# A change to a kernel

A Trainium2 kernel in Tile for eight cores. Each change is traced through the code before it is run; then its result is given, and at the end why.

## The inputs

From the reference program:

~~~python
D_MODEL = 1024
BATCH = 1
SEQ = 1024
DEPTH = 1
HEAD_DIM = 64
BLK = 128
NSA_HEADS = 4
NSA_CMP_LEN = 32
NSA_CMP_STRIDE = 16
NSA_CMP_HIDDEN = 256
NSA_SEL_BLK = 64
NSA_N_SEL = 16
NSA_N_LOCAL = 2
NSA_WINDOW = 512
SWA_HEADS = 8
SWA_KV_HEADS = 2
SWA_WINDOW = 128
SB_HEADS = 4
N_BUCKETS = 32
T5_MAX_DISTANCE = 4096
N_BIAS_HEADS = NSA_HEADS + SWA_HEADS
MIX_WIDTH = (NSA_HEADS + SWA_HEADS + SB_HEADS) * HEAD_DIM
D_FF = ((8 * D_MODEL // 3 + 255) // 256) * 256
IN_SPLITS = (NSA_HEADS * HEAD_DIM,
             HEAD_DIM, HEAD_DIM,
             HEAD_DIM, HEAD_DIM,
             HEAD_DIM, HEAD_DIM,
             3 * NSA_HEADS,
             SWA_HEADS * HEAD_DIM, SWA_KV_HEADS * HEAD_DIM, SWA_KV_HEADS * HEAD_DIM,
             SB_HEADS * HEAD_DIM, SB_HEADS * HEAD_DIM, SB_HEADS * HEAD_DIM)
IN_WIDTH = sum(IN_SPLITS)
RMS_EPS = 1e-6
FORCE_SCORE = 1e6
kernel_name = 'hybrid_nsa_swa_stickbreaking_block'
_drawn_inputs = setup_float32
def setup_float32(seed: int = 0) -> dict:
    key = jax.random.key(0)
    ks = jax.random.split(key, 18)
    nrm = lambda k, shape, sc: jax.random.normal(k, shape, jnp.float32) * sc
    gain = lambda k, shape: 1.0 + 0.05 * jax.random.normal(k, shape, jnp.float32)
    L = NSA_CMP_LEN
    return {
        'x': nrm(ks[0], (BATCH, SEQ, D_MODEL), 1.0),
        'rel_bias': nrm(ks[1], (N_BUCKETS, N_BIAS_HEADS), 0.2),
        'ln_attn_pre': gain(ks[2], (DEPTH, D_MODEL)),
        'w_in': nrm(ks[3], (DEPTH, D_MODEL, IN_WIDTH), D_MODEL ** -0.5),
        'nsa_cmp_pos': nrm(ks[4], (DEPTH, 2, L, HEAD_DIM), 0.2),
        'nsa_phi_w1': nrm(ks[5], (DEPTH, 2, L * HEAD_DIM, NSA_CMP_HIDDEN), (L * HEAD_DIM) ** -0.5),
        'nsa_phi_b1': nrm(ks[6], (DEPTH, 2, NSA_CMP_HIDDEN), 0.02),
        'nsa_phi_w2': nrm(ks[7], (DEPTH, 2, NSA_CMP_HIDDEN, HEAD_DIM), NSA_CMP_HIDDEN ** -0.5),
        'swa_sinks': nrm(ks[8], (DEPTH, SWA_HEADS), 0.5),
        'grp_norm_g': gain(ks[9], (DEPTH, MIX_WIDTH)),
        'w_out': nrm(ks[10], (DEPTH, MIX_WIDTH, D_MODEL), MIX_WIDTH ** -0.5),
        'ln_attn_post': gain(ks[11], (DEPTH, D_MODEL)),
        'ln_ffn_pre': gain(ks[12], (DEPTH, D_MODEL)),
        'ffn_w_gate': nrm(ks[13], (DEPTH, D_MODEL, D_FF), D_MODEL ** -0.5),
        'ffn_w_up': nrm(ks[14], (DEPTH, D_MODEL, D_FF), D_MODEL ** -0.5),
        'ffn_w_down': nrm(ks[15], (DEPTH, D_FF, D_MODEL), D_FF ** -0.5),
        'ln_ffn_post': gain(ks[16], (DEPTH, D_MODEL)),
    }
def setup_float32(seed=0):
    import zlib
    import numpy as np
    out = dict(_drawn_inputs(seed))
    spreads = {}
    factors = {'nsa_phi_b1': 4.82, 'swa_sinks': 7.31}
    for name, (base, spread) in spreads.items():
        noise = np.random.default_rng([zlib.crc32(name.encode()), seed]).standard_normal(out[name].shape)
        drawn = base * np.exp(spread * noise) if base else spread * noise
        out[name] = __import__('jax').numpy.asarray(drawn.astype(out[name].dtype))
    for name, factor in factors.items():
        out[name] = (out[name] * factor).astype(out[name].dtype)
    return out
def setup_inputs():
    return {k: jnp.asarray(v).astype(jnp.bfloat16) for k, v in setup_float32(0).items()}
~~~

## The kernel

This version passes the check below. Parts that the changes do not touch are left out, as marked.

~~~python
import contextlib
import numpy as np
import ml_dtypes
from concourse import mybir
import concourse.bass as bass
from concourse.replica_groups import get_cc_xor_peer_info
BF = mybir.dt.bfloat16
F32 = mybir.dt.float32
I32 = mybir.dt.int32
ACTF = mybir.ActivationFunctionType
ALU = mybir.AluOpType
NEG = -1e30
EPS = 1e-6
E30 = float(np.exp(-30.0))
L_LO = 2.0 ** -60
L_HI = 2.0 ** 60
# ... lines 17 to 67 left out
def kernel(tc, ins, outs):
    nc = tc.nc
    out = outs[0]
    groups = [list(range(8))]
    ET = mybir.EngineType
    oh_d = nc.inline_tensor(_onehot(), name="c_onehot")
# ... lines 74 to 77 left out
    with contextlib.ExitStack() as st:
        cp = st.enter_context(tc.sbuf_pool(name="cp", bufs=1))
        bp = st.enter_context(tc.sbuf_pool(name="bp", bufs=1))
        ap = st.enter_context(tc.sbuf_pool(name="ap", bufs=1))
        sp = st.enter_context(tc.sbuf_pool(name="sp", bufs=3))
        pp = st.enter_context(tc.psum_pool(name="pp", bufs=4))
        po = st.enter_context(tc.psum_pool(name="po", bufs=3))
        pm = st.enter_context(tc.psum_pool(name="pm", bufs=1))
        st.enter_context(tc.manual_schedule(engines={ET.PE, ET.Activation, ET.DVE, ET.SP, ET.Pool}))
        def mm(o, lhsT, rhs, start, stop):
            return nc.tensor.matmul(o, lhsT=lhsT, rhs=rhs, start=start, stop=stop, skip_group_check=True)
        def sbank(name, dt=F32, shape=(128, 512)):
            return pp.tile(list(shape), dt, name=name, tag="s")
        def obank(name):
            return po.tile([128, 512], F32, name=name, tag="o")
        def mbank(name, dt=F32, shape=(128, 512)):
            return pm.tile(list(shape), dt, name=name, tag="m")
        V, A, G = nc.vector, nc.scalar, nc.gpsimd
        A.preload_act_table_set("natural_log_exp_and_others")
        pid = nc.sync.partition_id()
        xk = cp.tile([128, 1024], BF, name="xk")
        nc.sync.dma_start(out=xk[:], in_=ins["x"][0][bass.ds(pid * 128, 128), :])
        cst = cp.tile([128, CW], BF, name="cst")
        nc.sync.dma_start(out=cst[:], in_=cst_d[bass.ds(pid, 1), :, :].squeeze(0))
        ident = cst[:, 0:128]
        tri = cst[:, 128:256]
        nones = cst[:, 256:384]
        perm = cst[:, 384:512]
        sel = cst[:, 512:640]
# ... lines 107 to 118 stand in the diff
        def ldwin(a, b):
# ... lines 120 to 125 stand in the diff
        w1 = cp.tile([128, 16, 64], BF, name="w1")
        posr = cp.tile([16, 128], BF, name="posr")
        b1 = cp.tile([64, 1], BF, name="b1")
        w2 = cp.tile([64, 2, 4, 64], BF, name="w2")
        snk = cp.tile([1, 8], BF, name="snk")
        grow2 = cp.tile([16, 128], BF, name="grow2")
        wo = bp.tile([128, 8, 1024], BF, name="wo", offset=0)
        gpost = cp.tile([128, 1024], BF, name="gpost")
        gfpost = cp.tile([128, 1024], BF, name="gfpost")
        V.tensor_copy(rb[32:36, :], oh[32:36, 2304:2320])
        V.tensor_copy(rb[0:32, 0:4], rb[0:32, 4:8])
        orow = cp.tile([1, 128], BF, name="orow")
        G.memset(orow[:], 1.0)
        vsel = cp.tile([1, 256], BF, name="vsel")
        G.memset(vsel[:], 0.0)
        G.memset(vsel[:, 64:192], 1.0)
        ones = cp.tile([128, 128], BF, name="ones")
        G.memset(ones[:], 1.0)
        QN = cp.tile([128, 2, 4, 128], BF, name="QN")
        QS = cp.tile([128, 2, 4, 128], BF, name="QS")
        QB = cp.tile([128, 4, 128], BF, name="QB")
        for q_ in (QN, QS):
            G.memset(q_[64:128, 0], 0.0)
            G.memset(q_[0:64, 1], 0.0)
        G.memset(QB[64:128, 0::2], 0.0)
        G.memset(QB[0:64, 1::2], 0.0)
        VA = ap.tile([128, 8, 4, 128], BF, name="VA", offset=18432)
        G.memset(VA[:, :, 0:3, 64:128], 1.0)
        G.memset(VA[:, :, 3, 0:64], 1.0)
        VC = cp.tile([64, 128], BF, name="VC")
        G.memset(VC[:], 1.0)
        scr = cp.tile([128, 1024], BF, name="scr")
        def rstd(ss, n, name):
            l = sp.tile([128, 1], F32, name=name + "l", tag="rl")
            A.activation(l[:], ss, ACTF.Ln, bias=EPS, scale=1.0 / n)
            r = sp.tile([128, 1], F32, name=name + "r", tag="rr")
            A.activation(r[:], l[:], ACTF.Exp, scale=-0.5)
            return r
        gcol = cp.tile([128, 24], F32, name="gcol")
        def norm_a(x, name):
            ss = sp.tile([128, 1], F32, name=name + "ss", tag="ss")
            A.activation(scr[:], x[:], ACTF.Square, accum_out=ss[:])
            r = rstd(ss[:], 1024, name)
            h = sp.tile([128, 1024], BF, name=name + "h", tag="hn", bufs=1)
            V.tensor_scalar(out=h[:], in0=x[:], scalar1=r[:], scalar2=None, op0=ALU.mult)
            return h
        def norm_b(h, gofs, name):
            hT = cp.tile([128, 8, 128], BF, name=name + "T", tag="hT", bufs=2)
            t = sbank(name + "tp", BF, (128, 1024))
            for k in range(8):
                nc.tensor.transpose(t[:, k * 128:(k + 1) * 128], h[:, k * 128:(k + 1) * 128], ident)
# ... lines 177 to 182 left out
        nc.tensor.transpose(gps[:], grow[:], ident[0:8, 0:8])
        V.tensor_copy(gcol[:, 0:8], gps[:])
        bA = sbank("bA")
        for q in range(16):
            mm(bA[:, q * 16:q * 16 + 16], oh[:, q * 128:q * 128 + 128], rb[:], q == 0, True)
        for q in range(16):
            mm(bA[0:16, 256 + q * 4:260 + q * 4], oh[:, 2048 + q * 16:2064 + q * 16], rb[:, 0:4], False, True)
# ... lines 190 to 193 left out
        hk = norm_b(hk_, 0, "hk")
# ... lines 195 to 200 left out
        nc.sync.dma_start(out=w1[:], in_=ins["nsa_phi_w1"][0, 0].rearrange("(l p) c -> p l c", p=128))
        nc.sync.dma_start(out=posr[:].rearrange("a (l d) -> a l d", l=2), in_=ins["nsa_cmp_pos"][0, 0].rearrange("(a l) d -> a l d", l=2))
        nc.sync.dma_start(out=b1[:], in_=ins["nsa_phi_b1"][0].rearrange("a c -> c a"))
        TA = cp.tile([128, 128, 8], BF, name="TA")
        TB = cp.tile([128, 32, 8], BF, name="TB")
        TC = cp.tile([63, 128, 4], BF, name="TC")
        nc.sync.dma_start(out=TA[:].rearrange("p c h -> p (c h)"),
                          in_=bass.AP(tensor=ebA_d, offset=113 * 8, ap=[[2048, 8], [8, 16], [1, 1024]]))
        nc.sync.dma_start(out=TB[:].rearrange("p c h -> p (c h)"),
                          in_=bass.AP(tensor=ebB_d, offset=113 * 8, ap=[[2048, 8], [8, 16], [1, 256]]))
        nc.sync.dma_start(out=TC[:].rearrange("p c h -> p (c h)"),
                          in_=bass.AP(tensor=ebC_d, offset=0, ap=[[8, 63], [1, 512]]))
        mineA = cp.tile([128, 640], BF, name="mineA")
        mineB = cp.tile([128, 512], BF, name="mineB")
        ka = sbank("ka")
        for k in range(8):
            mm(ka[:, 0:128], win[:, k, 256:384], hk[:, k, :], k == 0, k == 7)
        for g in range(2):
            for k in range(8):
                mm(ka[64 * g:64 * g + 64, 128:256], win[:, k, 384 + 128 * g:448 + 128 * g], hk[:, k, :], k == 0, k == 7)
        va = sbank("va")
        for k in range(8):
            mm(va[:, 0:128], hk[:, k, :], win[:, k, 384:640].rearrange("p (g c) -> p g c", g=2)[:, :, 64:128], k == 0, k == 7)
        V.tensor_copy(mineA[:, 0:256], ka[:, 0:256])
        for k in range(8):
            mm(va[:, 128:256], hk[:, k, :], win[:, k, 1292:1420], k == 0, k == 7)
        A.copy(mineA[:, 384:640], va[:, 0:256])
        for k in range(8):
            mm(ka[:, 256:384], win[:, k, 1164:1292], hk[:, k, :], k == 0, k == 7)
        evA = V.tensor_copy(mineA[:, 256:384], ka[:, 256:384])
        everyA = ap.tile([128, 8, 640], BF, name="everyA", offset=0)
        with tc.collective(replica_groups=groups, shared_outs=[everyA[:]], sems=1) as cc:
            (recv,) = cc.sems
            cc.remote_dma_broadcast_einops(everyA[:], mineA[:], remote_sem=recv, repeat="R p f -> S p R f")
# ... lines 235 to 243 stand in the diff
        nc.sync.dma_start(out=grow2[0:8, :], in_=ins["ln_ffn_pre"][0].rearrange("(k p) -> k p", p=128))
        gg = ins["grp_norm_g"][0]
        nc.sync.dma_start(out=grow2[8:10, :], in_=gg[0:256].rearrange("(k p) -> k p", p=128))
        nc.sync.dma_start(out=grow2[10:14, :].rearrange("t (g c) -> t g c", g=2),
                          in_=gg[256:768].rearrange("(g t c) -> t g c", g=2, t=4))
        nc.sync.dma_start(out=grow2[14:16, :], in_=gg[768:1024].rearrange("(k p) -> k p", p=128))
        hq_ = norm_a(xq, "hq")
        hq = norm_b(hq_, 0, "hq")
        def qproj(n, c0):
            ps = sbank("qp")
            for t in range(n):
                for k in range(8):
                    mm(ps[:, t * 128:(t + 1) * 128], win[:, k, c0 + 128 * t:c0 + 128 * t + 128], hq[:, k, :], k == 0, k == 7)
            return ps[:, 0:n * 128].rearrange("p (a i) -> p a i", a=n)
        def qcopy(b, o, i):
            if b == 0:
                A.mul(o, i, 0.125)
            else:
                V.tensor_scalar(out=o, in0=i, scalar1=0.125, scalar2=None, op0=ALU.mult)
        ps = qproj(2, 0)
        gl = mbank("gl")
        for k in range(8):
            mm(gl[:, 0:12], hq[:, k, :], win[:, k, 640:652], k == 0, k == 7)
        for b in range(2):
            for par in range(2):
                qcopy(b, QN[64 * b:64 * b + 64, b, par::2, :], ps[64 * par:64 * par + 64, :, :])
        gate = cp.tile([128, 12], F32, name="gate")
        A.activation(gate[:], gl[:, 0:12], ACTF.Exp, scale=-1.0)
        V.tensor_scalar(out=gate[:], in0=gate[:], scalar1=1.0, scalar2=None, op0=ALU.add)
# ... lines 273 to 275 left out
        pps = mbank("pps", BF, (128, 16))
        nc.tensor.transpose(pps[:], posr[:], ident[0:16, 0:16])
        posT = cp.tile([128, 16], BF, name="posT")
        V.tensor_copy(posT[:], pps[:])
        pb = mbank("pb")
# ... lines 281 to 283 left out
        V.tensor_tensor(out=cb[:], in0=pb[0:64, 0:1], in1=b1[:], op=ALU.add)
        ncb = cp.tile([64, 1], F32, name="ncb")
        V.tensor_scalar(out=ncb[:], in0=cb[:], scalar1=-1.0, scalar2=None, op0=ALU.mult)
        Gt = cp.tile([64, 3, 4, 128], BF, name="Gt")
        for x in range(3):
            gb = sbank("gb")
            for h in range(4):
                mm(gb[0:64, 128 * h:128 * h + 128], gateb[:, 4 * x + h:4 * x + h + 1].broadcast_to((128, 64)), ident, True, True)
# ... lines 292 to 303 stand in the diff
            mm(s[:], sel, everyA[:, 4 * hf:4 * hf + 4, 0:128], True, True)
            V.tensor_copy(kvd[0:64, hf * 512 + 1:hf * 512 + 513], s[0:64, :])
            A.copy(kvd[64:128, hf * 512:hf * 512 + 512], s[64:128, :])
        hps = mbank("hps")
        for l in range(16):
            rhs = bass.AP(tensor=kvd[:].tensor, offset=kvd[:].offset + 2 * l + 1, ap=[kvd[:].ap[0], [16, 63]])
            mm(hps[0:64, 0:63], w1[:, l, :], rhs, l == 0, l == 15)
        he = cp.tile([64, 63], F32, name="he")
        A.activation(he[:], hps[0:64, 0:63], ACTF.Exp, bias=ncb[:], scale=-1.0)
        V.tensor_scalar(out=he[:], in0=he[:], scalar1=1.0, scalar2=None, op0=ALU.add)
        V.reciprocal(he[:], he[:])
        hh = cp.tile([64, 64], BF, name="hh")
        G.memset(hh[:], 0.0)
        V.scalar_tensor_tensor(out=hh[:, 0:63], in0=hps[0:64, 0:63], scalar=cb[:], in1=he[:], op0=ALU.add, op1=ALU.mult)
        hall = cp.tile([64, 8, 64], BF, name="hall")
        with tc.collective(replica_groups=groups, shared_outs=[hall[:]], sems=1) as cc:
# ... lines 320 to 350 stand in the diff
        nc.sync.dma_start(out=wo[64:128, 2:6, :], in_=wod[512:768].rearrange("(t p) c -> p t c", p=64))
        nc.sync.dma_start(out=wo[:, 6:8, :], in_=wod[768:1024].rearrange("(k p) c -> p k c", p=128))
        nc.sync.dma_start(out=gpost[:], in_=ins["ln_attn_post"][0:1, :].broadcast_to((128, 1024)))
        nc.sync.dma_start(out=gfpost[:], in_=ins["ln_ffn_post"][0:1, :].broadcast_to((128, 1024)))
        wg = cp.tile([128, 8, FF], BF, name="wg")
        wu = cp.tile([128, 8, FF], BF, name="wu")
        wd = cp.tile([128, NFF, 1024], BF, name="wd")
        wgd = ins["ffn_w_gate"][0].rearrange("(k p) c -> p k c", p=128)
        wud = ins["ffn_w_up"][0].rearrange("(k p) c -> p k c", p=128)
        wdd = ins["ffn_w_down"][0].rearrange("(k p) c -> p k c", p=128)
        for (a, b) in ((0, 512), (512, 1024), (1024, 1408)):
            nc.sync.dma_start(out=wg[:, :, a:b], in_=wgd[:, :, a:b])
# ... lines 363 to 377 stand in the diff
            def fin_a(name, lrow, obase, lbase, o):
                lnl = sp.tile([128, 512], F32, name="lnl", tag="ab", bufs=3)
# ... lines 380 to 399 stand in the diff
                    o = banks[f"sw{g}"]
                    b = 64 * g
                    rl = fin_a(f"sw{g}", 64 - b, b, 64 - b, o)
                    V.tensor_tensor(out=mixT[b:b + 64, 2:6, :].rearrange("p a i -> p (a i)"), in0=o[b:b + 64, :], in1=rl[b:b + 64, :], op=ALU.mult)
            def sub_max(dst, key, h0, nh, lo, hi, rows=128):
                if mr is not None:
                    mm(dst, orow[:, 0:rows], mr[key][:, h0:h0 + nh, lo:hi], False, True)
            units = []
            def band_units(tiles, wmax, t0, kb_, vi, name, key):
                state = {}
                def bias_ap(w):
# ... lines 411 to 417 stand in the diff
                        state[js] = []
                        for x, j in enumerate(js):
                            w = min(wmax, W[j])
                            pv = ps[:, off:off + 4 * w].rearrange("p (h i) -> p h i", h=4)
                            mm(pv, perm, bias_ap(w), x == 0, False)
                            mm(pv, KA(1, j), QN[:, kb_, :, 16 * j:16 * j + w], False, True)
# ... lines 424 to 430 stand in the diff
                        for x, (j, off, w) in enumerate(state[js]):
                            mm(ov[:, :, 16 * j:16 * j + w], VA[:, j, vi, :], p[:, off:off + 4 * w].rearrange("p (h i) -> p h i", h=4),
                               first and x == 0, last)
                    return s0, s1
                n = len(tiles)
                for q, js in enumerate(tiles):
                    units.append(unit(js, q == 0, q == n - 1))
# ... lines 438 to 444 stand in the diff
                    ps = sbank("ss")
                    pv = ps[:].rearrange("p (j g h i) -> p j g h i", j=2, g=2, h=4)
                    mm(ps[:], perm, TB[:].rearrange("p c h -> p h c").unsqueeze(1).broadcast_to((128, 2, 8, 32)), True, False)
                    for jj in range(2):
                        j = 2 * jp + jj
                        w = min(32, 128 - 16 * j)
# ... lines 451 to 457 stand in the diff
                        j = 2 * jp + jj
                        w = min(32, 128 - 16 * j)
                        for g in range(2):
                            mm(banks[f"sw{g}"][:].rearrange("p (h i) -> p h i", h=4)[:, :, 16 * j:16 * j + w],
                               VA[:, j, 2 + g, :], pr[:, jj, g, :, 0:w], False, j == 7)
                return s0, s1
# ... lines 464 to 470 stand in the diff
                        V.tensor_copy(kcT[:], kcp[0:64, 0:64])
                        for q in range(4):
                            mm(kcp[0:63, 64:128], hall[:, 4 + q, 0:63], w2[:, 1, q, :], q == 0, q == 3)
                        V.tensor_copy(VC[0:63, 0:64], kcp[0:63, 64:128])
                    ps = sbank("sc")
# ... lines 476 to 494 stand in the diff
                    units[t - 2][1]()
                if t - 4 in fins:
                    fins[t - 4]()
            ts = cp.tile([64, 4, 128], BF, name="ts")
            V.tensor_tensor(out=ts[:].rearrange("p h i -> p (h i)"), in0=tmps[0][:], in1=tmps[1][:], op=ALU.add)
# ... lines 500 to 510 stand in the diff
        SB = {}
        def sb0(t):
            z = sbank("z")
            off = 0
            ent = []
            for x, j in enumerate(sb_tiles[t]):
                w = W[j]
                zv = z[:, off:off + 4 * w].rearrange("p (h i) -> p h i", h=4)
                for h in range(4):
                    mm(zv[:, h, :], everyB[:, j, 128 * (h // 2):128 * (h // 2) + 128], QB[:, h, 16 * j:128], x == 0 and h == 0, False)
                mm(zv[:, :, 0:16], ident, sbm.unsqueeze(1).broadcast_to((128, 4, 16)), False, True)
                ent.append((j, off, w))
                off += 4 * w
            ab = sp.tile([128, 512], F32, name="ab", tag="ab", bufs=3)
# ... lines 525 to 530 stand in the diff
        def sb1(t):
            z, ent, off, s = SB[t]
            mm(z[:, 0:off], tri, s[:], False, False)
            for (j, o, w) in ent:
                sps.append((j, s[:, o:o + 4 * w].rearrange("p (h i) -> p h i", h=4)))
            for (j, o, w) in ent:
                zv = z[:, o:o + 4 * w].rearrange("p (h i) -> p h i", h=4)
                for (j2, s2) in sps:
                    if j2 > j:
                        mm(zv[:, :, 16 * (j2 - j):w], nones, s2, False, False)
            a = sp.tile([128, 512], BF, name="a", tag="P", bufs=4)
            A.activation(a[:, 0:off], z[:, 0:off], ACTF.Exp)
            SB[t] = (a, ent)
        def sb2(t):
            a, ent = SB[t]
            for (j, o, w) in ent:
                av = a[:, o:o + 4 * w].rearrange("p (h i) -> p h i", h=4)
                for h in range(4):
                    b = 64 * (h % 2)
# ... lines 550 to 612 stand in the diff
        sq = ap.tile([128, 8, 128], BF, name="sq", offset=14336)
        rg = cp.tile([128, 3, 128], F32, name="rg")
        rgb = cp.tile([128, 3, 128], BF, name="rgb")
        mixn = ap.tile([128, 8, 128], BF, name="mixn", offset=16384)
        gsp = mbank("gsp")
        GR = [(0, 2), (2, 6), (6, 8)]
        for g, (a, b) in enumerate(GR):
            V.tensor_tensor(out=sq[:, a:b, :], in0=mixT[:, a:b, :], in1=mixT[:, a:b, :], op=ALU.mult)
            for k in range(a, b):
                mm(gsp[:, 128 * g:128 * g + 128], ones[:], sq[:, k, :], k == a, k == b - 1)
            A.activation(rg[:, g, :], gsp[:, 128 * g:128 * g + 128], ACTF.Ln, bias=EPS, scale=1.0 / (128 * (b - a)))
            A.activation(rgb[:, g, :], rg[:, g, :], ACTF.Exp, scale=-0.5)
        y = [sbank("y0"), sbank("y1")]
        for g, (a, b) in enumerate(GR):
            for k in range(a, b):
                V.scalar_tensor_tensor(out=mixn[:, k, :], in0=mixT[:, k, :], scalar=gcol[:, 16 + k:17 + k],
                                       in1=rgb[:, g, :], op0=ALU.mult, op1=ALU.mult)
                for hf in range(2):
                    mm(y[hf][:], mixn[:, k, :], wo[:, k, 512 * hf:512 * hf + 512], k == 0, k == 7)
        def post(ps2, gt, res, dst, name):
            s2 = sp.tile([128, 2], F32, name=name + "s2", tag="s2")
            for hf in range(2):
                A.activation(scr[:, 512 * hf:512 * hf + 512], ps2[hf][:], ACTF.Square, accum_out=s2[:, hf:hf + 1])
            ss = sp.tile([128, 1], F32, name=name + "ss", tag="ss")
            V.tensor_tensor(out=ss[:], in0=s2[:, 0:1], in1=s2[:, 1:2], op=ALU.add)
            r = rstd(ss[:], 1024, name)
            tmp = ap.tile([128, 1024], F32, name=name + "t", offset=10240)
            for hf in range(2):
                c = slice(512 * hf, 512 * hf + 512)
                V.scalar_tensor_tensor(out=tmp[:, c], in0=ps2[hf][:], scalar=r[:], in1=gt[:, c], op0=ALU.mult, op1=ALU.mult)
                V.tensor_tensor(out=dst[:, c], in0=tmp[:, c], in1=res[:, c], op=ALU.add)
        x1 = ap.tile([128, 1024], F32, name="x1", offset=0)
# ... lines 645 to 647 left out
        A.preload_act_table_set("silu_and_others")
        MASKN = 16
        def swap(dst, src, recv):
            for arm in tc.SwitchCoreId([ET.Pool], n=128):
                pi = get_cc_xor_peer_info(arm.logical, 1)
                assert bin(pi.peer_dma_mask).count("1") == MASKN
                cc.remote_dma(dst[:], src[:], remote_sem=recv, pid=pi.peer_pid, routing_id=pi.peer_routing_id,
                              dma_engine_mask=pi.peer_dma_mask)
            cc.wait_inc(recv, MASKN, acquire=[dst[:]])
        h2p = ap.tile([128, 8, 128], BF, name="h2p", offset=4096)
        fr = ap.tile([128, 1024], BF, name="fr", offset=8192)
        pair_cc = tc.collective(replica_groups=groups, stream="pair", shared_outs=[h2p[:], fr[:]], sems=2)
        cc = pair_cc.__enter__()
        swap(h2p, h2, cc.sems[0])
        actT = cp.tile([128, 2, NFF, 128], BF, name="actT", tag="e1")
        def gate_up(src, s, m0, n):
            g_ = sbank("fg")
            u_ = sbank("fu")
            for (ps, w) in ((g_, wg), (u_, wu)):
                for t in range(n):
                    for k in range(8):
                        mm(ps[:, t * 128:(t + 1) * 128], w[:, k, (m0 + t) * 128:(m0 + t + 1) * 128], src[:, k, :], k == 0, k == 7)
            sl = sp.tile([128, 512], BF, name="sl", tag="P", bufs=4)
            A.activation(sl[:, 0:n * 128], g_[:, 0:n * 128], ACTF.Silu)
            V.tensor_tensor(out=actT[:, s, m0:m0 + n, :].rearrange("p a i -> p (a i)"), in0=u_[:, 0:n * 128], in1=sl[:, 0:n * 128], op=ALU.mult)
# ... lines 673 to 675 left out
        A.preload_act_table_set("natural_log_exp_and_others")
# ... lines 677 to 683 left out
        fs = ap.tile([128, 1024], BF, name="fs", offset=6144)
        A.copy(fs[:, 0:512], fp[0][:])
        V.tensor_copy(fs[:, 512:1024], fp[1][:])
        swap(fr, fs, cc.sems[1])
        pair_cc.__exit__(None, None, None)
        f = down(0, False)
        for hf in range(2):
            mm(f[hf][:], ident, fr[:, 512 * hf:512 * hf + 512], False, True)
        x2 = ap.tile([128, 1024], BF, name="x2", offset=18432)
        post(f, gfpost, x1, x2, "p2")
# ... lines 694 to 699 stand in the diff
~~~

## The check

Each version is built for the chip and then run in the instruction-level simulator with its race detector on. The run must end, and the outputs must be finite and agree with the reference within bounds. A version can fail by a data race, a semaphore race, a deadlock, NaN or inf, wrong values, a read of memory that it has not written, or a refusal by the build. The simulator fills memory that was never written with NaN and refuses most reads of bytes that still belong to an earlier tile. Tile gives a tile its slot at its first write; tiles of one tag take their slots in the order in which the code first writes them, while other ready work may be reordered; a deadlock over slots is found when the kernel is built.

## Change 1, to the kernel above

~~~diff
--- before.py
+++ after.py
@@ -107,12 +107,6 @@
         flip63 = cst[0:63, 640:703]
         sbm = cst[:, 704:720]
         emp = cst[0:1, 720:848]
-        rb = cp.tile([36, 16], BF, name="rb")
-        nc.sync.dma_start(out=rb[0:32, 4:16], in_=ins["rel_bias"][:, :])
-        oh = cp.tile([36, 2320], BF, name="oh", tag="e1")
-        nc.sync.dma_start(out=oh[:], in_=oh_d[bass.ds(pid, 1), :, :].squeeze(0))
-        grow = cp.tile([8, 128], BF, name="grow")
-        nc.sync.dma_start(out=grow[:], in_=ins["ln_attn_pre"][0].rearrange("(k p) -> k p", p=128))
         big = bp.tile([128, 8, 2188], BF, name="win", offset=0)
         win = big
         wr = ins["w_in"][0].rearrange("(k p) c -> p k c", p=128)
@@ -120,6 +114,12 @@
             return nc.sync.dma_start(out=win[:, :, a:b], in_=wr[:, :, a:b])
         ldwin(256, 652)
         ldwin(1164, 1420)
+        rb = cp.tile([36, 16], BF, name="rb")
+        nc.sync.dma_start(out=rb[0:32, 4:16], in_=ins["rel_bias"][:, :])
+        oh = cp.tile([36, 2320], BF, name="oh", tag="e1")
+        nc.sync.dma_start(out=oh[:], in_=oh_d[bass.ds(pid, 1), :, :].squeeze(0))
+        grow = cp.tile([8, 128], BF, name="grow")
+        nc.sync.dma_start(out=grow[:], in_=ins["ln_attn_pre"][0].rearrange("(k p) -> k p", p=128))
         xq = cp.tile([128, 1024], BF, name="xq")
         nc.sync.dma_start(out=xq[:].unsqueeze(1), in_=ins["x"][0].rearrange("(i r) d -> i r d", r=8)[:, bass.ds(pid, 1), :])
         ldwin(0, 256)
@@ -235,9 +235,9 @@
             cc.wait_inc(recv, 16, acquire=[everyA[:]])
         def after(dma, ins_):
             tc.add_manual_dep(dma.ins, ins_.ins.name, mybir.DependencyInfo(mybir.DependencyClass.Sync, mybir.DependencyReason.DATA), reason="behind the exchange")
-        d = ldwin(652, 1164)
+        d = ldwin(1676, 2188)
         after(d, evA)
-        ldwin(1676, 2188)
+        ldwin(652, 1164)
         ldwin(1420, 1676)
         nc.sync.dma_start(out=w2[:], in_=ins["nsa_phi_w2"][0].rearrange("v (q p) d -> p v q d", p=64))
         nc.sync.dma_start(out=snk[:], in_=ins["swa_sinks"][:, :])
@@ -292,12 +292,12 @@
             (A.copy if x % 2 == 0 else V.tensor_copy)(Gt[:, x].rearrange("p h i -> p (h i)"), gb[0:64, :])
         er4 = cp.tile([1, 4, 128], BF, name="er4")
         V.tensor_copy(er4[:], emp.unsqueeze(1).broadcast_to((1, 4, 128)))
-        ps = qproj(4, 652)
-        for b in range(2):
-            for par in range(2):
-                qcopy(b, QS[64 * b:64 * b + 64, b, par::2, :], ps[64 * par:64 * par + 64, 2 * b:2 * b + 2, :])
         def KA(t, j):
             return everyA[:, j, t * 128:(t + 1) * 128]
+        for v, (c, o) in enumerate([(384, 0), (448, 0), (512, 0), (576, 64)]):
+            for j2 in range(2):
+                js = slice(4 * j2, 4 * j2 + 4)
+                G.tensor_copy(VA[:, js, v, o:o + 64], everyA[:, js, c:c + 64])
         kvd = cp.tile([128, 1025], BF, name="kvd")
         for hf in range(2):
             s = sbank("cs")
@@ -320,31 +320,6 @@
             (recv,) = cc.sems
             cc.remote_dma_broadcast_einops(hall[:], hh[:], remote_sem=recv, repeat="R p f -> S p R f")
             cc.wait_inc(recv, 16, acquire=[hall[:]])
-        kb = sbank("kb")
-        for t in range(2):
-            for k in range(8):
-                mm(kb[:, t * 128:t * 128 + 128], win[:, k, 1676 + 128 * t:1804 + 128 * t], hk[:, k, :], k == 0, k == 7)
-        V.tensor_copy(mineB[:, 0:256], kb[:, 0:256])
-        vb = sbank("vb")
-        for k in range(8):
-            mm(vb[:, 0:256], hk[:, k, :], win[:, k, 1932:2188], k == 0, k == 7)
-        V.tensor_copy(mineB[:, 256:512], vb[:, 0:256])
-        everyB = ap.tile([128, 8, 512], BF, name="everyB", offset=10240)
-        with tc.collective(replica_groups=groups, shared_outs=[everyB[:]], sems=1) as cc:
-            (recv,) = cc.sems
-            cc.remote_dma_broadcast_einops(everyB[:], mineB[:], remote_sem=recv, repeat="R p f -> S p R f")
-            cc.wait_inc(recv, 16, acquire=[everyB[:]])
-        ps = qproj(2, 1420)
-        for b in range(2):
-            qcopy(b, QB[64 * b:64 * b + 64, b::2, :], ps[64 * b:64 * b + 64])
-        for j2 in range(2):
-            js = slice(4 * j2, 4 * j2 + 4)
-            for v, (c, o) in enumerate([(384, 0), (448, 0), (512, 0), (576, 64)]):
-                G.tensor_copy(VA[:, js, v, o:o + 64], everyA[:, js, c:c + 64])
-        es = cp.tile([1, 8], F32, name="es")
-        A.activation(es[:], snk[:], ACTF.Exp)
-        esr = cp.tile([1, 8, 128], BF, name="esr")
-        V.tensor_copy(esr[:], es[:].unsqueeze(2).broadcast_to((1, 8, 128)))
         wod = ins["w_out"][0]
         nc.sync.dma_start(out=wo[:, 0:2, :], in_=wod[0:256].rearrange("(k p) c -> p k c", p=128))
         nc.sync.dma_start(out=wo[0:64, 2:6, :], in_=wod[256:512].rearrange("(t p) c -> p t c", p=64))
@@ -363,15 +338,51 @@
             nc.sync.dma_start(out=wu[:, :, a:b], in_=wud[:, :, a:b])
         for (a, b) in ((0, 4), (4, 8), (8, 11)):
             nc.sync.dma_start(out=wd[:, a:b, :], in_=wdd[:, a:b, :])
+        everyB = ap.tile([128, 8, 512], BF, name="everyB", offset=10240)
+        def hook_kv2():
+            kb = sbank("kb")
+            for t in range(2):
+                for k in range(8):
+                    mm(kb[:, t * 128:t * 128 + 128], win[:, k, 1676 + 128 * t:1804 + 128 * t], hk[:, k, :], k == 0, k == 7)
+            V.tensor_copy(mineB[:, 0:256], kb[:, 0:256])
+            vb = sbank("vb")
+            for k in range(8):
+                mm(vb[:, 0:256], hk[:, k, :], win[:, k, 1932:2188], k == 0, k == 7)
+            V.tensor_copy(mineB[:, 256:512], vb[:, 0:256])
+            with tc.collective(replica_groups=groups, shared_outs=[everyB[:]], sems=1) as cc:
+                (recv,) = cc.sems
+                cc.remote_dma_broadcast_einops(everyB[:], mineB[:], remote_sem=recv, repeat="R p f -> S p R f")
+                cc.wait_inc(recv, 16, acquire=[everyB[:]])
+        def hook_qs():
+            ps = qproj(4, 652)
+            for b in range(2):
+                for par in range(2):
+                    qcopy(b, QS[64 * b:64 * b + 64, b, par::2, :], ps[64 * par:64 * par + 64, 2 * b:2 * b + 2, :])
+        def hook_qb():
+            ps = qproj(2, 1420)
+            for b in range(2):
+                qcopy(b, QB[64 * b:64 * b + 64, b::2, :], ps[64 * b:64 * b + 64])
+        es = cp.tile([1, 8], F32, name="es")
+        A.activation(es[:], snk[:], ACTF.Exp)
+        esr = cp.tile([1, 8, 128], BF, name="esr")
+        V.tensor_copy(esr[:], es[:].unsqueeze(2).broadcast_to((1, 8, 128)))
         mixT = cp.tile([128, 8, 128], BF, name="mixT")
         W = [128 - 16 * j for j in range(8)]
-        okc = cp.tile([1, 8], F32, name="okc")
+        okc = cp.tile([1, 512], F32, name="okc")
+        G.memset(okc[:], 1.0)
         kcT = cp.tile([64, 64], BF, name="kcT")
-        def attention(mr, check):
+        def attention(mr=None, mrow=None, hooks=None):
             banks = {}
             tmps = {}
-            nok = [0]
-            def softmax_tile(ps, n, rows=128):
+            def softmax_tile(ps, n, rows=128, parts=()):
+                if mrow is not None:
+                    sc = sp.tile([128, 512], F32, name="sc", tag="ab", bufs=3)
+                    A.copy(sc[0:rows, 0:n], ps[0:rows, 0:n])
+                    red = sp.tile([1, 512], F32, name="red", tag="cl", bufs=1)
+                    G.tensor_reduce(out=red[:, 0:n], in_=sc[0:rows, 0:n], axis=mybir.AxisListType.C, op=ALU.max)
+                    for (dst, off, w) in parts:
+                        V.tensor_tensor(out=dst, in0=dst, in1=red[:, off:off + 4 * w].rearrange("p (h i) -> p h i", h=4)[:, :, 0:dst.shape[2]], op=ALU.max)
+                    return None
                 p = sp.tile([128, 512], BF, name="P", tag="P", bufs=4)
                 A.activation(p[0:rows, 0:n], ps[0:rows, 0:n], ACTF.Exp)
                 return p
@@ -380,20 +391,20 @@
                 rl = sp.tile([128, 512], BF, name="rl", tag="rlx", bufs=2)
                 A.activation(lnl[obase:obase + 64, :], o[lbase:lbase + 64, :], ACTF.Ln)
                 A.activation(rl[obase:obase + 64, :], lnl[obase:obase + 64, :], ACTF.Exp, scale=-1.0)
-                if check:
-                    c = nok[0]
-                    nok[0] += 1
-                    cl = sp.tile([128, 512], F32, name="cl", tag="cl", bufs=1)
-                    V.tensor_scalar(out=cl[0:1, :], in0=o[lbase:lbase + 1, :], scalar1=L_LO, scalar2=L_HI, op0=ALU.max, op1=ALU.min)
-                    V.scalar_tensor_tensor(out=cl[32:33, :], in0=cl[0:1, :], scalar=1.0, in1=o[lbase:lbase + 1, :],
-                                           op0=ALU.mult, op1=ALU.is_equal, accum_out=okc[:, c:c + 1])
+                if mr is None:
+                    lc = sp.tile([1, 512], F32, name="lc", tag="lc", bufs=1)
+                    V.tensor_copy(lc[:], o[lbase:lbase + 1, :])
+                    cl = sp.tile([1, 512], F32, name="cl", tag="cl", bufs=1)
+                    for lim, op in ((L_LO, ALU.is_ge), (L_HI, ALU.is_le)):
+                        G.tensor_scalar(out=cl[:], in0=lc[:], scalar1=lim, scalar2=None, op0=op)
+                        G.tensor_tensor(out=okc[:], in0=okc[:], in1=cl[:], op=ALU.mult)
                 return rl
             def fin_nsa(idx, name):
                 o = banks[name]
                 rl = fin_a(name, 64, 0, 64, o)
                 t = cp.tile([64, 512], BF, name=f"nt{idx}", tag=f"nt{idx}")
                 V.tensor_tensor(out=t[:], in0=o[0:64, :], in1=rl[0:64, :], op=ALU.mult)
-                V.tensor_tensor(out=t[:], in0=t[:], in1=Gt[:, idx].rearrange("p h i -> p (h i)"), op=ALU.mult)
+                G.tensor_tensor(out=t[:], in0=t[:], in1=Gt[:, idx].rearrange("p h i -> p (h i)"), op=ALU.mult)
                 tmps[idx] = t
             def fin_swa():
                 for g in range(2):
@@ -411,7 +422,7 @@
                     return TA[:, 0:w, t0:t0 + 4].rearrange("p c h -> p h c")
                 def unit(js, first, last):
                     def s0():
-                        if first:
+                        if first and mrow is None:
                             banks[name] = obank(name)
                         ps = sbank("sn")
                         off = 0
@@ -424,7 +435,7 @@
                             sub_max(pv, key, 0, 4, 16 * j, 16 * j + w)
                             state[js].append((j, off, w))
                             off += 4 * w
-                        state[(js, "p")] = softmax_tile(ps, off)
+                        state[(js, "p")] = softmax_tile(ps, off, 128, mrow and [(mrow[key][:, :, 16 * j:16 * j + w], o_, w) for (j, o_, w) in state[js]])
                     def s1():
                         p = state[(js, "p")]
                         ov = banks[name][:].rearrange("p (h i) -> p h i", h=4)
@@ -438,7 +449,7 @@
             def swa_unit(jp):
                 st_ = {}
                 def s0():
-                    if jp == 0:
+                    if jp == 0 and mrow is None:
                         for g in range(2):
                             banks[f"sw{g}"] = obank(f"osw{g}")
                             mm(banks[f"sw{g}"][:], vsel[:, 128 * g:128 * g + 128], (esr if mr is None else mr["esr"])[:, 4 * g:4 * g + 4, :], True, False)
@@ -451,7 +462,9 @@
                         for g in range(2):
                             mm(pv[:, jj, g, :, 0:w], KA(2, j), QS[:, g, :, 16 * j:16 * j + w], False, True)
                             sub_max(pv[:, jj, g, :, 0:w], "swa", 4 * g, 4, 16 * j, 16 * j + w)
-                    st_["p"] = softmax_tile(ps, 512)
+                    st_["p"] = softmax_tile(ps, 512, 128, mrow and [
+                        (mrow["swa"][:, 4 * g:4 * g + 4, 16 * (2 * jp + jj):min(128, 16 * (2 * jp + jj) + 32)], 256 * jj + 128 * g, 32)
+                        for jj in range(2) for g in range(2)])
                 def s1():
                     pr = st_["p"][:].rearrange("p (j g h i) -> p j g h i", j=2, g=2, h=4)
                     for jj in range(2):
@@ -464,7 +477,7 @@
             def cmp_unit():
                 st_ = {}
                 def s0():
-                    if mr is None:
+                    if mr is None and mrow is None:
                         kcp = mbank("kcp")
                         for q in range(4):
                             mm(kcp[0:64, 0:64], w2[:, 0, q, :], hall[:, q, :], q == 0, q == 3)
@@ -476,19 +489,25 @@
                     mm(ps[0:63, :], flip63, TC[:].rearrange("p c h -> p h c"), True, False)
                     mm(ps[0:63, :], kcT[:, 0:63], QN[0:64, 0, :, :], False, True)
                     sub_max(ps[0:63, :].rearrange("p (h i) -> p h i", h=4), "cmp", 0, 4, 0, 128, 63)
-                    st_["p"] = softmax_tile(ps, 512, 63)
+                    st_["p"] = softmax_tile(ps, 512, 63, mrow and [(mrow["cmp"][:], 0, 128)])
                 def s1():
                     banks["oc"] = oc = obank("oc")
                     mm(oc[:], vsel[:, 0:128], er4[:].rearrange("p h i -> p (h i)"), True, False)
                     mm(oc[:], VC[0:63, :], st_["p"][0:63, :], False, True)
                 return s0, s1
             band_units([(0,), (1, 7), (2, 6), (3, 5), (4,)], 128, 0, 0, 0, "oslc", "slc")
+            band_units([(0, 5), (1, 6), (2, 7), (3,), (4,)], 80, 4, 1, 1, "owin", "win")
             units.extend(swa_unit(jp) for jp in range(4))
-            band_units([(0, 5), (1, 6), (2, 7), (3,), (4,)], 80, 4, 1, 1, "owin", "win")
             units.append(cmp_unit())
-            fins = {4: lambda: fin_nsa(1, "oslc"), 8: fin_swa, 13: lambda: fin_nsa(2, "owin"), 14: lambda: fin_nsa(0, "oc")}
+            fins = {4: lambda: fin_nsa(1, "oslc"), 9: lambda: fin_nsa(2, "owin"), 13: fin_swa, 14: lambda: fin_nsa(0, "oc")}
             n = len(units)
+            if mrow is not None:
+                for s0, _ in units:
+                    s0()
+                return
             for t in range(n + 5):
+                if hooks and t in hooks:
+                    hooks[t]()
                 if t < n:
                     units[t][0]()
                 if 0 <= t - 2 < n:
@@ -500,11 +519,11 @@
             t2 = tmps[2][:].rearrange("p (h i) -> p h i", h=4)
             for par in range(2):
                 V.tensor_tensor(out=mixT[64 * par:64 * par + 64, 0:2, :], in0=ts[:, par::2, :], in1=t2[:, par::2, :], op=ALU.add)
-        attention(None, True)
+        attention(hooks={5: hook_kv2, 10: hook_qs, 14: hook_qb})
         okm = cp.tile([1, 1], F32, name="okm")
-        V.tensor_reduce(out=okm[:], in_=okc[:, 0:5], op=ALU.min, axis=mybir.AxisListType.X)
+        V.tensor_reduce(out=okm[:], in_=okc[:], op=ALU.min, axis=mybir.AxisListType.X)
         badf = cp.tile([1, 1], I32, name="badf")
-        V.tensor_scalar(out=badf[:], in0=okm[:], scalar1=511.5, scalar2=None, op0=ALU.is_lt)
+        V.tensor_scalar(out=badf[:], in0=okm[:], scalar1=0.5, scalar2=None, op0=ALU.is_lt)
         banks_sb = obank("osb")
         sps = []
         sb_tiles = [(7, 6, 5), (4,), (3,), (2,), (1,), (0,)]
@@ -525,6 +544,9 @@
             V.tensor_scalar(out=ab[:, 0:off], in0=z[:, 0:off], scalar1=30.0, scalar2=None, op0=ALU.min)
             A.activation(ab[:, 0:off], ab[:, 0:off], ACTF.Exp)
             A.activation(ab[:, 0:off], ab[:, 0:off], ACTF.Ln, bias=E30, scale=E30)
+            SB[t] = (z, ent, off, ab)
+        def sb0b(t):
+            z, ent, off, ab = SB[t]
             s = cp.tile([128, off], BF, name=f"spj{t}")
             V.scalar_tensor_tensor(out=s[:], in0=z[:, 0:off], scalar=30.0, in1=ab[:, 0:off], op0=ALU.max, op1=ALU.add)
             SB[t] = (z, ent, off, s)
@@ -550,63 +572,34 @@
                     mm(banks_sb[b:b + 64, 128 * (h // 2) + 16 * j:128 * (h // 2) + 128],
                        everyB[:, j, 256 + 64 * h:320 + 64 * h], av[:, h, :], j == 7 and h < 2, j == 0)
         nt = len(sb_tiles)
-        for t in range(nt + 3):
+        for t in range(nt + 4):
             if t < nt:
                 sb0(t)
             if 0 <= t - 1 < nt:
+                sb0b(t - 1)
                 sb1(t - 1)
             if 0 <= t - 2 < nt:
                 sb2(t - 2)
         V.tensor_copy(mixT[:, 6:8, :].rearrange("p a i -> p (a i)"), banks_sb[:, 0:256])
         bad = nc.values_load(badf[0:1, 0:1], min_val=0, max_val=1)
         with tc.If(bad > 0):
-            idf = cp.tile([128, 128], F32, name="idf", tag="e1")
-            V.tensor_copy(idf[:], ident)
+            mrow = {}
+            for key, heads, off in (("slc", 4, 16384), ("win", 4, 18432), ("swa", 8, 20480), ("cmp", 4, 24576)):
+                mrow[key] = bp.tile([1, heads, 128], F32, name="mrow_" + key, offset=off)
+                V.memset(mrow[key][:], -3e38)
+            attention(mrow=mrow)
+            skf = cp.tile([1, 8, 128], F32, name="skf", tag="e1")
+            V.tensor_copy(skf[:], snk[:].unsqueeze(2).broadcast_to((1, 8, 128)))
+            V.tensor_tensor(out=mrow["swa"][:], in0=mrow["swa"][:], in1=skf[:], op=ALU.max)
+            V.scalar_tensor_tensor(out=mrow["cmp"][:], in0=er4[:], scalar=1.0, in1=mrow["cmp"][:], op0=ALU.is_lt, op1=ALU.mult)
             mr = {}
-            def maxima(key, heads, kt, qap, tap, wmax):
-                row = bp.tile([1, heads, 128], F32, name="mrow" + key, offset=16384)
-                V.memset(row[:], -3e38)
-                for h in range(heads):
-                    for j in range(8):
-                        w = min(wmax, W[j])
-                        ps = sbank("gx")
-                        mm(ps[0:w, 0:128], tap(h, w), perm, True, False)
-                        mm(ps[0:w, 0:128], qap(h, 16 * j, 16 * j + w), kt(j), False, True)
-                        mc = sp.tile([128, 1], F32, name="mc", tag="ss")
-                        V.tensor_reduce(out=mc[0:w, :], in_=ps[0:w, 0:128], op=ALU.max, axis=mybir.AxisListType.X)
-                        pt = mbank("gt")
-                        nc.tensor.transpose(pt[0:1, 0:w], mc[0:w, :], idf[0:w, 0:w])
-                        V.tensor_tensor(out=row[:, h, 16 * j:16 * j + w], in0=row[:, h, 16 * j:16 * j + w], in1=pt[0:1, 0:w], op=ALU.max)
-                return row
-            def negate(key, row, heads):
-                nr = bp.tile([1, heads, 128], BF, name="nr_" + key, offset={"slc": 26624, "win": 27648, "swa": 28672, "cmp": 30720}[key])
-                V.tensor_scalar(out=nr[:], in0=row[:], scalar1=-1.0, scalar2=None, op0=ALU.mult)
-                mr[key] = nr
-            negate("slc", maxima("slc", 4, lambda j: KA(1, j), lambda h, a, b: QN[:, 0, h, a:b], lambda h, w: TA[:, 0:w, h], 128), 4)
-            negate("win", maxima("win", 4, lambda j: KA(1, j), lambda h, a, b: QN[:, 1, h, a:b], lambda h, w: TA[:, 0:w, 4 + h], 80), 4)
-            row = maxima("swa", 8, lambda j: KA(2, j), lambda h, a, b: QS[:, h // 4, h % 4, a:b], lambda h, w: TB[:, 0:w, h], 32)
-            skf = bp.tile([1, 8, 128], F32, name="skf", offset=20480)
-            V.tensor_copy(skf[:], snk[:].unsqueeze(2).broadcast_to((1, 8, 128)))
-            V.tensor_tensor(out=row[:], in0=row[:], in1=skf[:], op=ALU.max)
-            negate("swa", row, 8)
+            for key, heads, off in (("slc", 4, 26624), ("win", 4, 27648), ("swa", 8, 28672), ("cmp", 4, 30720)):
+                mr[key] = bp.tile([1, heads, 128], BF, name="nr_" + key, offset=off)
+                V.tensor_scalar(out=mr[key][:], in0=mrow[key][:], scalar1=-1.0, scalar2=None, op0=ALU.mult)
             V.tensor_tensor(out=skf[:], in0=skf[:], in1=mr["swa"][:], op=ALU.add)
             mr["esr"] = bp.tile([1, 8, 128], BF, name="esr2", offset=31744)
             A.activation(mr["esr"][:], skf[:], ACTF.Exp)
-            row = bp.tile([1, 4, 128], F32, name="mrowc", offset=16384)
-            for h in range(4):
-                ps = sbank("gx")
-                mm(ps[:, 0:63], TC[:, :, h], flip63, True, False)
-                mm(ps[:, 0:63], QN[0:64, 0, h, :], kcT[:, 0:63], False, True)
-                mc = sp.tile([128, 1], F32, name="mc", tag="ss")
-                V.tensor_reduce(out=mc[:], in_=ps[:, 0:63], op=ALU.max, axis=mybir.AxisListType.X)
-                pt = mbank("gt")
-                nc.tensor.transpose(pt[0:1, 0:128], mc[:], idf[:])
-                V.tensor_copy(row[:, h, :], pt[0:1, 0:128])
-            inv = bp.tile([1, 4, 128], F32, name="inv", offset=24576)
-            V.tensor_scalar(out=inv[:], in0=er4[:], scalar1=-1.0, scalar2=1.0, op0=ALU.mult, op1=ALU.add)
-            V.tensor_tensor(out=row[:], in0=row[:], in1=inv[:], op=ALU.mult)
-            negate("cmp", row, 4)
-            attention(mr, False)
+            attention(mr=mr)
         gp2 = mbank("gp2", BF, (128, 16))
         nc.tensor.transpose(gp2[:], grow2[:], ident[0:16, 0:16])
         V.tensor_copy(gcol[:, 8:24], gp2[:])
@@ -694,6 +687,14 @@
         ev2 = bp.tile([128, 8, 1024], BF, name="ev2", offset=16384)
         with tc.collective(replica_groups=groups, shared_outs=[ev2[:]], sems=1) as cc:
             (recv,) = cc.sems
-            cc.remote_dma_broadcast_einops(ev2[:], x2[:], remote_sem=recv, repeat="R p f -> S p R f")
-            cc.wait_inc(recv, 16, acquire=[ev2[:]])
-        nc.sync.dma_start(out=out[0].rearrange("(i r) d -> i r d", r=8), in_=ev2[:])
+            for arm in tc.SwitchCoreId([ET.Pool], n=128):
+                base = arm.logical - arm.logical % 8
+                r = arm.logical % 8
+                pi = get_cc_xor_peer_info(arm.logical, r)
+                cc.remote_dma(ev2[:, r, :], x2[:], remote_sem=recv, pid=pi.peer_pid, routing_id=pi.peer_routing_id,
+                              dma_engine_mask=pi.peer_dma_mask)
+                if r == 0:
+                    total = sum(bin(get_cc_xor_peer_info(base + q, q).peer_dma_mask).count("1") for q in range(8))
+                    cc.wait_inc(recv, total, acquire=[ev2[:]])
+        with tc.If(pid == 0):
+            nc.sync.dma_start(out=out[0].rearrange("(i r) d -> i r d", r=8), in_=ev2[:])
~~~

### Trace

1. Hunks in order.
 - rb, oh and grow loads move behind two `ldwin` calls.
 - Exchanged `ldwin` order: 1676:2188 first, then 652:1164.
 - QS projection leaves the prologue; VA copies (Pool) move ahead of kvd.
 - kb/vb, the everyB collective and the QB projection become hooks traced after the wo, wg, wu, wd loads. okc grows to [1,512]; `attention` gains mrow and hooks.
 - fin_a check moves to Pool with tags "lc" and "cl"; the Gt multiply moves to Pool.
 - Units and fins are reordered ("o" banks, 3 slots).
 - The stick-breaking step splits into sb0/sb0b (tag "s").
 - The fallback is rewritten (bp offsets 16384 to 33792, skf in "e1").
 - The last broadcast becomes a send to one core, with `tc.If(pid == 0)` around the store.

2. Early loads. The first readers of oh and rb, `V.tensor_copy(rb[32:36, :], oh[32:36, 2304:2320])` and `V.tensor_copy(rb[0:32, 0:4], rb[0:32, 4:8])`, still follow the new places; grow is read later by a transpose. The `win` column sets stay disjoint, and 256:652 and 1164:1420 are loaded before the everyA work. Closed.

3. Does `wo` overwrite `win` before the hooks read it? `wo` is bp offset 0, 8*1024*2 = 16384 bytes. `win` is also offset 0, 8*2188*2 = 35008 bytes. hook_kv2 at k=0 reads columns from 1676, byte 3352, inside wo's range, and is traced after the wo DMAs. Tile gives wo its bytes at its first write, and win's release depends on all its accessors, the hooks included. The wo DMA therefore waits on SP for hook_qb. Could that wait be a cycle? Up to the end of the first attention, everything behind it on SP is wo, gpost, gfpost, wg, wu, wd. PE up to hook_qb needs, among others, win, hk, hq, w1, TA, TB and everyA. snk, w2 and all win loads precede wo on SP. The exchange is issued and awaited on the collective's side, not through these SP loads. No printed line before hook_qb reads wo or the FFN weights, so SP only starts late.

4. Hook times. Units: oslc 0-4, owin 5-9, swa 10-13, cmp 14; n=15, t runs 0..19. Hook 10 fills QS before unit 10's s0 in the same trip, its first QS reader. Hook 14 fills QB, first read in sb0. Hook 5 produces everyB, first read in sb0. QS and QB zero halves were memset earlier by Pool. Closed.

5. "o" slots. oslc is first written at t=2 and finishes at t=8. owin is first written at t=7 and finishes at t=13. sw0 and sw1 are first written at t=10: owin, sw0, sw1 make three. oc is first written at t=16, after owin's finish at 13. sw finishes at t=17, oc at 18, and osb follows. First-write order is also release order, so no slot cycle.

6. Fins. Keys 4, 9, 13, 14 run at t=8, 13, 17, 18, while the final s1 calls run at 6, 11, 15, 16. Good. `lc` is copied out of PSUM by VectorE, so Pool's compares read SBUF only; the Trainium skill on PSUM bars GpSimd there. The Gt multiply has t and Gt in SBUF. okc is memset to 1.0, multiplied by 0/1, min-reduced and compared with 0.5; 2^-60 and 2^60 are unchanged. lc with one slot merely makes DVE wait for Pool, and cl is written and read by Pool alone in fin_a. Pool sits in the everyB wait during trip 5; every core's mineB comes from PE and DVE work earlier in trace, needing nothing behind that Pool wait.

7. sb split. Trip t runs sb0(t), then sb0b(t-1), sb1(t-1), sb2(t-2). At most two z tiles live in four "s" slots. sb0b turns the fourth entry from ab to s before sb1 unpacks it. ab has three slots. The last tile, t=5, gets sb0b/sb1 at trip 6 and sb2 at trip 7; range is 0..9. Closed.

8. Fallback. mrow ranges: 16384-18432, 18432-20480, 20480-24576, 24576-26624; nr tiles 26624, 27648, 28672, 30720 and esr2 31744-33792, no overlap, all above wo. In mrow mode only s0 runs; bank allocations and kcp are guarded. Swa j=7 uses min(128, 144), 16 columns, sliced by `dst.shape[2]`. `G.tensor_reduce` over C is partition work, for which the Trainium skill's GPSIMD page names this engine. er4 and kcT are already written. skf follows oh in "e1", and actT comes later.

9. Space. okc grows by 2016 bytes, lc adds 2048. Approximate printed cp total: 67584 for wg, wu, wd plus about 63040 for the rest, with CW taken as 848. bp 35008, ap 18432+8192 = 26624, sp about 18830 (hn 2048, P 4096, ab 6144, rlx 2048, cl 2048, lc 2048, columns). Sum about 211090. The limit the Trainium skill's SBUF page implies is about 208 KiB = 212992. Around 1900 bytes remain, less any tile in the omitted lines. The printed lines fit, but an exact total cannot be formed.

10. Final gather. For rank r the peer is logical xor r, which is rank 0 of the group. Eight senders write disjoint ev2[:, r, :], and the r==0 arm sends to itself. total sums the mask bits of each sender base+q with xor q, the same masks the sends use, so the count matches. Do other cores wait? Their arms have no wait_inc, and nothing increments their recv. x2 is never overwritten afterwards. Core 0's `acquire=[ev2[:]]` stands between the arrivals and the SP store; Tile's dependency on ev2 carries it from Pool to SP.

11. `tc.If(pid == 0)` uses a register on SP, and the body holds one SP DMA. Cores 1-7 leave out unwritten; which cores' outputs are compared is not printed. The wait inside an arm is likewise builder behaviour that is not shown.

12. Weighing. No printed access is found unordered or unwritten. The riskiest new access is wo over win; it is closed by the release depending on every accessor, with SP's wait acyclic. Residual doubts are the 1900-byte margin and the one-core output. The forecast is a pass.

Verdict before the run: it passes the check (chance of passing: 66 in 100).

### Result

The version passed the check.

## Why change 1 passed

A near version read memory that it had not written, or went out of bounds:

~~~text
concourse.bass_interp.WorkerFailure: Worker process crashed during simulation: 3 (exit code 1), 4 (exit code 1), 5 (exit code 1), 6 (exit code 1), 7 (exit code 1), 8 (exit code 1)
Worker 3 raised RuntimeError: Attempt to read data for sbuf tensor ev2_2176 (id: 230) accessed memory that's potentially conflicting with
- win_124 (line 110, id: 8)
(The other workers' errors are in this exception's `raised`, and on stderr.)
~~~

From that version to this one:

~~~diff
--- before.py
+++ after.py
@@ -697,3 +697,4 @@
                     total = sum(bin(get_cc_xor_peer_info(base + q, q).peer_dma_mask).count("1") for q in range(8))
                     cc.wait_inc(recv, total, acquire=[ev2[:]])
-        nc.sync.dma_start(out=out[0].rearrange("(i r) d -> i r d", r=8), in_=ev2[:])
+        with tc.If(pid == 0):
+            nc.sync.dma_start(out=out[0].rearrange("(i r) d -> i r d", r=8), in_=ev2[:])
~~~

The place nearest to breaking is the last store. After the change every core sends `x2` only to `arm.logical` xor r, rank 0 of its group, so cores 1 to 7 never receive an `ev2`. Their `ev2` bytes (bp offset 16384, 8*1024*2 = 16384 bytes, ending at 32768) still lie inside `win` (offset 0, 35008 bytes).

The line that keeps it right is `with tc.If(pid == 0):` around `nc.sync.dma_start(out=out[0]...`. The near version differs only there: the store ran on every core, and worker 3 reported that `ev2_2176` "accessed memory that's potentially conflicting with" `win_124`, with 4 to 8 crashing too. That fits the receiverless cores; why one of the seven is missing from the list is not shown. The rule comes from the check: most reads of bytes that still belong to an earlier tile are refused.

On core 0 the store is safe because `wait_inc(recv, total, acquire=[ev2[:]])` declares the arrivals, and a later read of `ev2` waits for the largest total over the arms. `total` sums the mask bits of the same eight sends, each filling its own `ev2[:, r, :]`.

`wo` over `win` also holds: its DMA follows the hooks' last reads of `win`, and nothing they need is queued behind it.

On a chip. No chip run of this version is shown, and a pass in the simulator leaves that open.

The trace in hindsight. The forecast was right. Step 10 decided most of it, showing matching counts and disjoint slices, but step 11 saw in the `If` only which outputs are compared, not that it keeps seven cores from reading `win` bytes; step 12 accordingly ranked `wo` first.

Step 6 is false: "Pool sits in the everyB wait during trip 5"; by default `wait_inc` executes nothing, and later accesses of `everyB` wait. Step 3's "awaited on the collective's side" is false if it means a wait at `wait_inc`, for the same reason: the engines that later read the exchanged tiles wait for the arrivals. Step 10 is false in "nothing increments their recv": no remote send does, but the join pads the other arms up to the largest total. Its "from Pool to SP" is false as step 6 is: Pool holds no wait to hand on, and the store itself waits.

Step 9's space sum guessed CW and could not count tiles in the left-out lines; the pass settles that it fits. It also settles step 11's one-core output for this check.

To carry over. When a broadcast into a tile that nothing else writes is narrowed to one receiving core, check that every later read of the destination runs only on that core, since on the others its bytes were never written or still belong to an earlier tile.
